# A change to a kernel

A Trainium2 kernel in raw Bass. Each change is traced through the code before it is run; then its result is given, and at the end why.

## The inputs

From the reference program:

~~~python
D_MODEL = 2048
BATCH = 1
SEQ = 512
DEPTH = 1
CHUNK = 64
QBLK = 128
N_MIXERS = 3
EPS = 1e-6
MLA_HEADS = 16
MLA_Q_LORA = 512
MLA_KV_LORA = 512
MLA_NOPE = 128
MLA_ROPE = 64
MLA_V = 128
ROPE_THETA = 10000.0
CONV_WIDTH = 3
SSM_D_INNER = 2 * D_MODEL
SSM_HEAD_DIM = 64
SSM_HEADS = SSM_D_INNER // SSM_HEAD_DIM
SSM_GROUPS = 8
SSM_STATE = 128
SSM_CONV = 4
SSM_CONV_DIM = SSM_D_INNER + 2 * SSM_GROUPS * SSM_STATE
SSM_IN_DIM = 2 * SSM_D_INNER + 2 * SSM_GROUPS * SSM_STATE + SSM_HEADS
MLP_HIDDEN = 4 * D_MODEL
N_MLA_LAYERS = len(range(0, DEPTH, N_MIXERS))
N_CONV_LAYERS = len(range(1, DEPTH, N_MIXERS))
N_SSM_LAYERS = len(range(2, DEPTH, N_MIXERS))
kernel_name = "hybrid_mla_shortconv_ssd_trunk"
~~~

The reference program's inputs, by name, type and shape:

~~~text
x: float32 [1, 512, 2048]
c: float32 [1, 2048]
positions: int32 [1, 512]
ada_w: float32 [1, 2, 2048, 6144]
ada_b: float32 [1, 2, 6144]
norm_pre: float32 [1, 2, 2048]
norm_post: float32 [1, 2, 2048]
mla_w_down: float32 [1, 2048, 1088]
mla_q_norm: float32 [1, 512]
mla_w_uq: float32 [1, 512, 3072]
mla_kv_norm: float32 [1, 512]
mla_w_ukv: float32 [1, 512, 4096]
mla_w_o: float32 [1, 2048, 2048]
conv_w_in: float32 [0, 2048, 6144]
conv_w: float32 [0, 3, 2048]
conv_w_out: float32 [0, 2048, 2048]
ssm_w_in: float32 [0, 2048, 10304]
ssm_conv_w: float32 [0, 4, 6144]
ssm_conv_b: float32 [0, 6144]
ssm_dt_bias: float32 [0, 64]
ssm_a_log: float32 [0, 64]
ssm_d: float32 [0, 64]
ssm_norm: float32 [0, 4096]
ssm_w_out: float32 [0, 4096, 2048]
mlp_up: float32 [1, 2048, 8192]
mlp_down: float32 [1, 8192, 2048]
~~~

## The kernel

This version passes the check below. Parts that the changes do not touch are left out, as marked.

~~~python
from contextlib import ExitStack
import concourse.bass as bass
from concourse import mybir
F32 = mybir.dt.float32
F32R = mybir.dt.float32r
I32 = mybir.dt.int32
ALU = mybir.AluOpType
ACT = mybir.ActivationFunctionType
AX_X = mybir.AxisListType.X
P = 128
D = 2048
KT = D // P
TOK = 512
TT = TOK // P
LORA = 512
LT = LORA // P
HEADS = 16
# ... lines 18 to 23 left out
PAIRS = HEADS // 2
HIDDEN = 4 * D
CH = 512
CHUNKS = HIDDEN // CH
SCALE = float(QD) ** -0.5
EPS = 1e-6
# ... lines 30 to 32 left out
UNIT = 2048
# ... lines 34 to 37 left out
U_MLP = 12 + 4 * (PAIRS - 1) + 2
# ... lines 39 to 41 left out
C_B = 0
C_C = N_B
C_PRE = C_C + KT
C_POST = C_PRE + 2 * KT
# ... lines 46 to 48 left out
S_QN, S_KN, S_QR, S_V, S_PT, S_AO = (0, 2), (4, 6), (8, 9), (10, 12), (14, 18), (22, 24)
# ... lines 50 to 55 left out
def trunk(nc, x, c, positions, ada_w, ada_b, norm_pre, norm_post, w_down, q_norm, w_uq, kv_norm,
          w_ukv, w_o, mlp_up, mlp_down, inv_freq, out):
    ctx = ExitStack()
    def sb(name, shape, dt=F32):
        return ctx.enter_context(nc.sbuf_tensor(name, shape, dt))
    def sem(name):
        return ctx.enter_context(nc.semaphore(name))
    big = sb("big", [P, 32, 512], F32R)
    y = sb("y", [P, TT, D])
    lat = sb("lat", [P, 2, 8, 512], F32R)
    raw = sb("raw", [P, 2, UNIT])
    split = sb("split", [P, 2, 2, UNIT], F32R)
    ada = sb("ada", [P, 2, UNIT])
    scr = sb("scr", [P, 5 * 512])
    krope = sb("krope", [P, 2, 2, 512], F32R)
    trig = sb("trig", [P, 2, TOK])
    acc = sb("acc", [P, 2, 512])
    ident = sb("ident", [P, P])
    ones = sb("ones", [P, P])
    mask_u = sb("mask_u", [P, P], F32R)
# ... lines 76 to 88 stand in the diff
    raw_full = [sem(f"raw_full{s}") for s in range(2)]
    ada_full = [sem(f"ada_full{s}") for s in range(3)]
    consts = sem("consts")
    ones_done = sem("ones_done")
    hi_done, lo_done, unit_used = sem("hi_done"), sem("lo_done"), sem("unit_used")
    ada_step = sem("ada_step")
    col_ps, col_saved = sem("col_ps"), sem("col_saved")
    par_ps, par_cols = sem("par_ps"), sem("par_cols")
    dve_own = sem("dve_own")
    c_exp = sem("c_exp")
    ss_done, var_done, sd_done, xn_done = sem("ss_done"), sem("var_done"), sem("sd_done"), sem("xn_done")
    xt_ps, xt_out = sem("xt_ps"), sem("xt_out")
    mod_done, h_hi, h_lo = sem("mod_done"), sem("h_hi"), sem("h_lo")
    down_ps, lat_out, sq_sum, lat_sum = (sem(n) for n in ("down_ps", "lat_out", "sq_sum", "lat_sum"))
    lat_var, lat_sd, lat_mul, lat_hi, lat_lo = (sem(n) for n in ("lat_var", "lat_sd", "lat_mul", "lat_hi", "lat_lo"))
    ang_done, trig_done = sem("ang_done"), sem("trig_done")
    kr_ps, kr_rot, kr_hi, kr_lo = sem("kr_ps"), sem("kr_rot"), sem("kr_hi"), sem("kr_lo")
    y_zero = sem("y_zero")
    pj_ps, pj_hi, pj_lo, q_rot = sem("pj_ps"), sem("pj_hi"), sem("pj_lo"), sem("q_rot")
# ... lines 108 to 119 stand in the diff
    up, dn = mlp_up[0], mlp_down[0]
    xt_view = y[:].rearrange("p t (k c) -> p k t c", c=P)
    def rows(w, r0, n, c0, cols):
        return w[r0:r0 + n * P, c0:c0 + cols].rearrange("(k p) n -> p k n", p=P)
    def raw_of(u, n, cols):
        return raw[:, u % 2, :n * cols].rearrange("p (k n) -> p k n", k=n)
    def halves(s, n, cols):
        return [split[:, s, i, :n * cols].rearrange("p (k n) -> p k n", k=n) for i in (0, 1)]
    def product(o, st, mv, first, last):
        nc.tensor.matmul(o, st[0], mv[1], start=first, stop=False)
        nc.tensor.matmul(o, st[0], mv[0], start=False, stop=False)
        return nc.tensor.matmul(o, st[1], mv[0], start=False, stop=last)
    def h_of(k):
# ... lines 133 to 138 stand in the diff
        r = raw[:, slot, :8 * 192].rearrange("p (k n) -> p k n", k=8)
        s = [split[:, slot, i, :].rearrange("p (k n) -> p k n", k=8) for i in (0, 1)]
        parts = [(r[:, :, 0:P], [s[0][:, :, 0:P], s[1][:, :, 0:P]])]
        r2 = r[:, :, P:192].rearrange("p k (h e) -> p k h e", h=2)
# ... lines 143 to 152 left out
        return y[:, n // 4, (n % 4) * 512:(n % 4 + 1) * 512]
    def lat_square(n):
        return y[:, 2, n * 512:(n + 1) * 512] if n < 4 else ada[:, 1, (n - 4) * 512:(n - 3) * 512]
    def lat_row(i, j):
# ... lines 157 to 162 stand in the diff
        def unit(u, src_list, slot, full=None):
            if not isinstance(u, int) or u >= 2:
                sp.wait_ge(lo_done, u - 1)
            for dst, src in src_list:
                sp.dma_start(dst, src).then_inc(full or raw_full[slot], 16)
        def ada_unit(m, slot, src, ring=2):
            if not isinstance(m, int):
                sp.wait_ge(ada_step, 4 * (m - 1))
            elif m == 2:
                sp.wait_ge(ang_done, 1)
            elif m >= ring:
                sp.wait_ge(ada_step, 4 * (m + 1 - ring))
            sp.dma_start(ada_slot(slot).rearrange("p (k n) -> p k n", k=4), src).then_inc(ada_full[slot], 16)
        b_rows = ada_b.rearrange("l s (r e) -> (l s r) e", e=P)
        sp.dma_start(scr[0:KT, P:2 * P], c.rearrange("b (r e) -> (b r) e", e=P)).then_inc(par_full, 16)
        sp.dma_start(scr[0:N_B, 0:P], b_rows).then_inc(par_full, 16)
        o = KT
        for a, n in ((norm_pre.rearrange("l s (r e) -> (l s r) e", e=P), 2 * KT),
# ... lines 181 to 183 left out
            sp.dma_start(scr[o:o + n, P:2 * P], a).then_inc(par_full, 16)
            o += n
        sp.dma_start(stat[:, 0:1], inv_freq).then_inc(par_full, 16)
        sp.dma_start(scr[:, 512:1024].bitcast(I32), positions.broadcast_to([P, TOK])).then_inc(par_full, 16)
        for t in range(TT):
            sp.dma_start(y[:, t, :], x2[t * P:(t + 1) * P, :]).then_inc(x_full[t], 16)
        m = 0
        for kk in range(4):
# ... lines 192 to 208 left out
        def pair_units(p, before=None):
            u = u_pair(p)
            first = isinstance(p, int) and p == 0
# ... lines 212 to 226 left out
            if first:
                sp.wait_ge(lat_lo, 8)
# ... lines 229 to 237 left out
        with sp.Fori(0, PAIRS - 1) as before:
            pair_units(before + 1, before)
        last = rows(w_out, (PAIRS - 1) * 256, 2, 0, D)
        cuts = [(k, a, b) for k in (0, 1) for a, b in ((0, 512), (512, 768), (768, 1024))]
# ... lines 242 to 272 stand in the diff
            down_unit(0, n)
        with sp.Fori(1, CHUNKS) as c_:
            for kk in range(4):
# ... lines 276 to 295 stand in the diff
        nc.gpsimd.memset(ident[:], 0.0).then_inc(consts, 1)
        nc.gpsimd.memset(mask_u[:].bitcast(F32), 0.0).then_inc(consts, 1)
        nc.gpsimd.memset(mask_v[:].bitcast(F32), 0.0).then_inc(consts, 1)
        nc.gpsimd.memset(krope[:].bitcast(F32), 0.0).then_inc(consts, 1)
        pool.wait_ge(consts, 4)
        nc.gpsimd.affine_select(out=ident[:], in_=ident[:], compare_op=ALU.not_equal, fill=1.0, base=0,
# ... lines 302 to 304 left out
        def lo(u, slot, words=UNIT):
            pool.wait_ge(hi_done, u + 1)
            nc.gpsimd.tensor_tensor(split[:, slot, 1, :words], raw[:, slot, :words],
                                    split[:, slot, 0, :words].bitcast(F32), ALU.subtract).then_inc(lo_done, 1)
        def lo_parts(u, parts):
# ... lines 310 to 312 left out
            op.then_inc(lo_done, 1)
        for kk in range(4):
            lo(U_A[kk], 0)
            lo(U_B[kk], 1, 4 * 384)
            for k in range(4 * kk, 4 * kk + 4):
                pool.wait_ge(h_hi, k + 1)
                G.tensor_tensor(big[:, 16 + k, :].rearrange("p (t c) -> p t c", t=TT), xt_view[:, k],
                                big[:, k, :].bitcast(F32).rearrange("p (t c) -> p t c", t=TT),
                                ALU.subtract).then_inc(h_lo, 1)
# ... lines 322 to 333 left out
        for t in range(TT):
            G.memset(y[:, t, :], 0.0).then_inc(y_zero, 1)
        with pool.Fori(1, PAIRS) as p:
            for j in range(4):
# ... lines 338 to 348 stand in the diff
        with pool.Fori(1, CHUNKS) as c_:
            for j in range(8):
                lo(U_MLP + 8 * c_ + j, j % 2)
    @block.scalar
    def _(act):
        def unit_hi(u, slot, used=None, count=None, parts=None, full=None, words=UNIT):
            act.wait_ge(*(full or (raw_full[slot], raw_count(u, slot))))
            if used is not None:
                act.wait_ge(used, count)
            for r, s in parts or [(raw[:, slot, :words], [split[:, slot, 0, :words]])]:
                op = nc.scalar.activation(s[0], r, ACT.Copy)
# ... lines 360 to 371 stand in the diff
            nc.scalar.activation(squares, y[:, t, :], ACT.Square, accum_out=stat[:, 4 + t:5 + t]).then_inc(ss_done, 1)
        act.wait_ge(var_done, 1)
        nc.scalar.activation(stat[:, 12:16], stat[:, 8:12], ACT.Sqrt).then_inc(sd_done, 1)
        for k in range(KT):
            act.wait_ge(xt_ps, k + 1)
            nc.scalar.activation(xt_view[:, k], ps[:, k % 4, :].rearrange("p (t c) -> p t c", t=TT),
                                 ACT.Copy).then_inc(xt_out, 1)
# ... lines 379 to 381 left out
        for kk in range(4):
# ... lines 383 to 388 left out
            for k in range(4 * kk, 4 * kk + 4):
                act.wait_ge(mod_done, k + 1)
                nc.scalar.activation(big[:, k, :].rearrange("p (t c) -> p t c", t=TT), xt_view[:, k],
                                     ACT.Copy).then_inc(h_hi, 1)
        def latent_out(n, b):
            act.wait_ge(down_ps, n + 1)
            nc.scalar.activation(lat_tile(n), ps[:, b, :], ACT.Copy)
            nc.scalar.activation(lat_square(n), ps[:, b, :], ACT.Square).then_inc(lat_out, 1)
        def latent_hi(i):
            act.wait_ge(lat_var, i + 1)
            nc.scalar.activation(lat_row(i, 0), lat_row(i, 0), ACT.Sqrt).then_inc(lat_sd, 1)
            for n in range(4 * i, 4 * i + 4):
                act.wait_ge(lat_mul, n + 1)
                nc.scalar.activation(lat[:, 0, n, :], lat_square(n), ACT.Copy).then_inc(lat_hi, 1)
# ... lines 403 to 409 left out
        unit_hi(10, 0, unit_used, 7, full=(q_full, 16 * Q_PARTS))
# ... lines 411 to 420 left out
        def pair(p):
            first = isinstance(p, int) and p == 0
# ... lines 423 to 434 left out
            def exps(hd):
# ... lines 436 to 439 left out
                for i in range(TT):
                    b, o = S_AT[i]
                    ln = (i + 1) * P
                    op = nc.scalar.activation(scr[:, P_AT[i]:P_AT[i] + ln], ps[:, b, o:o + ln], ACT.Exp,
                                              bias=stat[:, 12 + i:13 + i], scale=SCALE,
                                              accum_out=stat[:, 16 + i:17 + i])
                op.then_inc(s_exp, 1)
            def turned_hi(hd):
# ... lines 448 to 451 left out
                for i in T_ORDER:
                    dst = big[:, S_PT[0]:S_PT[0] + i + 1, i * P:(i + 1) * P]
                    b, o = t_at(i, hd)
                    src = ps[:, b, o:o + (i + 1) * P].rearrange("p (j c) -> p j c", c=P)
                    nc.scalar.activation(dst, src, ACT.Copy).then_inc(t_hi, 1)
# ... lines 457 to 469 left out
            for hd in (0, 1):
                nc.scalar.activation(big[:, S_AO[0] + hd, :], ps[:, (7, 4)[hd], :], ACT.Copy).then_inc(ao_hi, 1)
            if first:
                unit_hi(13, 1, pj_ps, 7)
            else:
                unit_hi(u + 5, 1, wo_ps, 16 * p)
# ... lines 476 to 495 stand in the diff
            for j in range(4):
                n = 4 * c_ + j
                act.wait_ge(up_ps, n + 1)
                if not (isinstance(c_, int) and j < 2):
                    act.wait_ge(act_sq, n - 1)
                nc.scalar.activation(scr[:, (j % 2) * 512:(j % 2 + 1) * 512], ps[:, j, :],
                                     ACT.Relu).then_inc(act_relu, 1)
                act.wait_ge(act_relu, n + 1)
# ... lines 504 to 518 stand in the diff
        def link(op):
            own[0] += 1
# ... lines 521 to 526 stand in the diff
        dve.wait_ge(c_exp, 1)
        link(V.tensor_scalar(csil[:, 1, :], csil[:, 1, :], 1.0, None, ALU.add))
        link(V.reciprocal(csil[:, 0, :], csil[:, 1, :]))
        link(V.tensor_tensor(csil[:, 0, :], pcol[:, C_C:C_C + KT], csil[:, 0, :], ALU.mult))
# ... lines 531 to 536 left out
        for i, shift in ((0, 0.25), (1, 0.0)):
            to = trig[:, i, :]
            link(V.tensor_scalar(cnt, ang, 1.0 / turn, shift, ALU.mult, ALU.add))
            link(V.tensor_scalar(cnt, cnt, magic, None, ALU.add))
            link(V.tensor_scalar(cnt, cnt, -magic, None, ALU.add))
            for n, c in enumerate((c1, c2, turn - c1 - c2)):
                link(V.tensor_scalar(part, cnt, -c, None, ALU.mult))
                link(V.tensor_tensor(to, to if n else ang, part, ALU.add))
# ... lines 545 to 555 stand in the diff
        link(V.reciprocal(stat[:, 16:20], stat[:, 12:16]))
        for t in range(TT):
            V.tensor_scalar(y[:, t, :], y[:, t, :], stat[:, 16 + t:17 + t], None, ALU.mult).then_inc(xn_done, 1)
        def ada_steps(chunk0, s0, s1):
            for s in range(s0, s1):
                k, row, which = s % 4, s % 16, s // 16
# ... lines 562 to 566 left out
                cols = ada_slot(slot)[:, k * 512:(k + 1) * 512]
# ... lines 568 to 573 left out
                else:
                    dve.wait_ge(ada_step, 16 * chunk0 + s)
                    op = V.scalar_tensor_tensor(out=acc[:, which, :], in0=cols, scalar=csil[:, 0, row:row + 1],
                                                in1=acc[:, which, :], op0=ALU.mult, op1=ALU.add)
                op.then_inc(ada_step, 1)
        for kk in range(4):
# ... lines 580 to 595 stand in the diff
            for n in range(4 * i + 1, 4 * i + 4):
                dve.wait_ge(lat_out, n + 1)
                op = V.tensor_tensor(first, first, lat_square(n), ALU.add)
                if n == 4 * i + 3:
# ... lines 600 to 602 left out
        def latent(i, gcol):
            dve.wait_ge(lat_sum, i + 1)
            V.tensor_scalar(lat_row(i, 0), ps[:, 7, :], 1.0 / LORA, EPS, ALU.mult, ALU.add).then_inc(lat_var, 1)
            dve.wait_ge(lat_sd, i + 1)
            link(V.reciprocal(lat_row(i, 1), lat_row(i, 0)))
            for n in range(4 * i, 4 * i + 4):
                g = gcol + n - 4 * i
                V.scalar_tensor_tensor(out=lat_square(n), in0=lat_tile(n), scalar=pcol[:, g:g + 1],
                                       in1=lat_row(i, 1), op0=ALU.mult, op1=ALU.mult).then_inc(lat_mul, 1)
# ... lines 612 to 621 left out
        V.tensor_tensor(scr[:, ROPE_A:ROPE_A + 512], scr[:, ROPE_A:ROPE_A + 512], scr[:, ROPE_B:ROPE_B + 512],
                        ALU.add).then_inc(kr_rot, 1)
# ... lines 624 to 633 left out
        def gate_sums(col, count):
            dve.wait_ge(col_ps, count)
            V.tensor_copy(sums[:, 1, bass.ds(col, 4)], ps[:, 5, 0:4]).then_inc(col_saved, 1)
        def pair(p):
            first = isinstance(p, int) and p == 0
# ... lines 639 to 658 left out
            def maxima(hd):
# ... lines 660 to 664 left out
                V.tensor_scalar(stat[:, 12:16], stat[:, 8:12], -SCALE, None, ALU.mult).then_inc(nbias, 1)
# ... lines 666 to 672 left out
            def turned_lo(hd):
                for n, i in enumerate(T_ORDER):
                    dve.wait_ge(t_hi, 8 * p + 4 * hd + max(n + 1, 2))
                    dst, hi = (big[:, s:s + i + 1, i * P:(i + 1) * P] for s in (S_PT[1], S_PT[0]))
                    b, o = t_at(i, hd)
                    src = ps[:, b, o:o + (i + 1) * P].rearrange("p (j c) -> p j c", c=P)
                    op = V.tensor_tensor(dst, src, hi.bitcast(F32), ALU.subtract)
                op.then_inc(t_lo, 1)
# ... lines 681 to 699 left out
            V.tensor_copy(sums[:, 0, bass.ds(4 * p, 4)], ps[:, 5, 0:4]).then_inc(col_saved, 1)
            drains(2, 20)
            turned_lo(1)
            drains(3, 24)
            ada_steps(m0, 28, 32)
            for hd in (0, 1):
# ... lines 706 to 716 stand in the diff
            pair(p)
# ... lines 718 to 767 stand in the diff
                s = scr[:, (2 + j % 2) * 512:(3 + j % 2) * 512]
                dve.wait_ge(act_relu, n + 1)
                V.tensor_tensor(s, r, r, ALU.mult).then_inc(act_sq, 1)
                dve.wait_ge(hid_hi, n + 1)
# ... lines 772 to 786 stand in the diff
        pe.wait_ge(consts, 7)
        nc.tensor.transpose(ps[:, 7, 0:N_B], scr[0:N_B, 0:P], ident[0:N_B, 0:N_B])
        n2 = N_PC - N_B
        nc.tensor.transpose(ps[:, 7, N_B:N_PC], scr[0:n2, P:2 * P], ident[0:n2, 0:n2]).then_inc(par_ps, 1)
        pe.wait_ge(xn_done, TT)
        for k in range(KT):
# ... lines 793 to 796 left out
            op.then_inc(xt_ps, 1)
# ... lines 798 to 805 left out
        for kk in range(4):
            if kk:
                pe.wait_ge(col_saved, 2 * kk)
            col_sum(2 * kk, 0, 7, 0)
            col_sum(2 * kk + 1, 1, 7, 4)
            if kk == 0:
                pe.wait_ge(xt_out, KT)
            for u, tiles in ((U_A[kk], range(0, 4)), (U_B[kk], range(4, 7))):
                pe.wait_ge(lo_done, u + 1)
                w = halves(u % 2, 4, 512 if tiles[0] == 0 else 384)
                for k in range(4):
                    if tiles[0] == 0:
                        pe.wait_ge(h_lo, 4 * kk + k + 1)
                    for j, b in enumerate(tiles):
# ... lines 820 to 822 left out
                        else:
# ... lines 824 to 827 left out
                            elif j == len(tiles) - 1:
                                op.then_inc(unit_used, 1)
# ... lines 830 to 832 left out
        pe.wait_ge(col_saved, 8)
        for i in (0, 1):
            pe.wait_ge(lo_done, U_C[i] + 1)
            w = halves(i, 8, 256)
            for part in (0, 1):
# ... lines 838 to 843 left out
                    op.then_inc(down_ps if part == 0 else kr_ps, 1)
                elif part == 1:
                    op.then_inc(unit_used, 1)
            if i == 1:
# ... lines 848 to 855 stand in the diff
            if not (m < 2 and isinstance(q, int)):
                if m >= 2:
                    pe.wait_ge(wo_added, 16 * q + m - 1)
            if isinstance(q, int) and m < 2:
                pe.wait_ge(wo_added, 16 * q)
            for k in (0, 1):
                st = [big[:, S_AO[i] + k, t * P:(t + 1) * P] for i in (0, 1)]
                mv = [v[:, k, (n % 2) * 512:(n % 2 + 1) * 512] for v in w]
                op = product(ps[:, m % 2, :], st, mv, k == 0, k == 1)
            op.then_inc(wo_ps, 1)
        def pair(p):
            first = isinstance(p, int) and p == 0
# ... lines 868 to 876 left out
            pe.wait_ge(lo_done, u + 1)
            if first:
                pe.wait_ge(lat_lo, 4)
            else:
                pe.wait_ge(wo_added, 16 * (p - 1))
# ... lines 882 to 890 left out
            pe.wait_ge(lo_done, u + 2)
# ... lines 892 to 928 left out
            def turn(hd):
# ... lines 930 to 933 left out
                elif not first:
                    pe.wait_ge(t_lo, 2 * p)
                    pe.wait_ge(col_saved, 8 + 2 * p)
                    pe.wait_ge(ao_lo, 2 * p)
# ... lines 938 to 958 left out
            if not first:
                pe.wait_ge(lo_done, u + 3)
                pe.wait_ge(ao_lo, 2 * p)
# ... lines 962 to 968 left out
            if not first:
                pe.wait_ge(lo_done, u + 4)
                wo_block(2, wo[1])
            turn(1)
            if not first:
                wo_block(3, wo[1])
            weighted(1)
        pair(0)
        with pe.Fori(1, PAIRS) as p:
# ... lines 978 to 1018 stand in the diff
                order = ([(k, t) for k in range(4) for t in range(TT)] if n == 0 else
                         [(k, t) for t in range(TT) for k in range(4)])
                for k, t in order:
                    if n == 0 and t == 0:
                        pe.wait_ge(hid_lo, 4 * c_ + k + 1)
                    if k == 0 and not (first and n == 0):
                        pe.wait_ge(dn_added, 16 * c_ + 4 * n - 4 + t + 1)
                    st = [lat[:, i, k, t * P:(t + 1) * P] for i in (0, 1)]
# ... lines 1027 to 1034 stand in the diff
    ctx.close()
_INS = ["x", "c", "positions", "ada_w", "ada_b", "norm_pre", "norm_post", "mla_w_down", "mla_q_norm",
        "mla_w_uq", "mla_kv_norm", "mla_w_ukv", "mla_w_o", "mlp_up", "mlp_down"]
def kernel(**inputs):
# ... lines 1039 to 1054 left out
~~~

## The check

Each version is built for the chip and then run in the instruction-level simulator with its race detector on. The run must end, and the outputs must be finite and agree with the reference within bounds. A version can fail by a data race, a semaphore race, a deadlock, NaN or inf, wrong values, a read of memory that it has not written, or a refusal by the build. The simulator fills memory that was never written with NaN and refuses most reads of bytes that still belong to an earlier tile.

## Change 1, to the kernel above

~~~diff
--- before.py
+++ after.py
@@ -76,13 +76,13 @@
     mask_v = sb("mask_v", [P, P], F32R)
     pcol = sb("pcol", [P, N_PC])
     csil = sb("csil", [P, 2, KT])
-    mod = sb("mod", [P, 2, 2, KT])
+    mod = sb("mod", [P, 2, KT])
     sums = sb("sums", [P, 2, 2 * KT])
-    gate = sb("gate", [P, 2, KT])
-    stat = sb("stat", [P, 32])
+    four = sb("four", [P, 4, KT])
+    stat = sb("stat", [P, 96])
     ps = ctx.enter_context(nc.psum_tensor("ps", [P, 8, 512], F32))
     x1_dram = nc.dram_tensor("x1_scratch", [TOK, D], F32, kind="Internal").ap()
-    gate_dram = nc.dram_tensor("gate_scratch", [2, D], F32, kind="Internal").ap()
+    row_dram = nc.dram_tensor("row_scratch", [4, D], F32, kind="Internal").ap()
     par_full = sem("par_full")
     x_full = [sem(f"x_full{t}") for t in range(TT)]
     q_full = sem("q_full")
@@ -108,12 +108,15 @@
     s_ps, s_max, nbias, s_exp, p_norm = (sem(n) for n in ("s_ps", "s_max", "nbias", "s_exp", "p_norm"))
     t_ps, t_hi, t_lo, pv_ps, ao_hi, ao_lo = (sem(n) for n in ("t_ps", "t_hi", "t_lo", "pv_ps", "ao_hi", "ao_lo"))
     wo_ps, wo_added = sem("wo_ps"), sem("wo_added")
-    gate_done, gate_put, gate_full = sem("gate_done"), sem("gate_put"), sem("gate_full")
+    four_done, four_ps, four_out, four_put = (sem(n) for n in ("four_done", "four_ps", "four_out", "four_put"))
+    row_full = [sem(f"row_full{i}") for i in range(4)]
     res_full = [sem(f"res_full{s}") for s in range(2)]
-    res_added, x1_put = sem("res_added"), sem("x1_put")
+    res_added, h_mul, h_add = sem("res_added"), sem("h_mul"), sem("h_add")
+    x1_put = [sem(f"x1_put{t}") for t in range(TT)]
+    x1_full = [sem(f"x1_full{t}") for t in range(TT)]
     up_ps, act_relu, act_sq, hid_hi, hid_lo = (sem(n) for n in ("up_ps", "act_relu", "act_sq", "hid_hi", "hid_lo"))
     dn_ps, dn_added = sem("dn_ps"), sem("dn_added")
-    out_put = sem("out_put")
+    blk_sq, blk_gate, out_done, out_put = (sem(n) for n in ("blk_sq", "blk_gate", "out_done", "out_put"))
     x2 = x.rearrange("b s d -> (b s) d")
     out2 = out.rearrange("b s d -> (b s) d")
     w_dn, w_q, w_kv, w_out = w_down[0], w_uq[0], w_ukv[0], w_o[0]
@@ -133,6 +136,14 @@
         return big[:, k, :], big[:, 16 + k, :]
     def res_tile(t):
         return ada[:, 1, :] if t % 2 == 0 else scr[:, 0:D]
+    lat_rows = [lat[:, 0, 4 * i:4 * i + 4, :].rearrange("p k n -> p (k n)").bitcast(F32) for i in (0, 1)]
+    row_at = [ada[:, 0, :], lat_rows[0], lat_rows[1], ada[:, 0, :]]
+    STATS = [(1, 0), (1, 1), (2, 0), (1, 2), (2, 1), (1, 3), (2, 2), (2, 3)] + [(3, t) for t in range(TT)]
+    def stat_cols(stage, t):
+        q = STATS.index((stage, t))
+        return [stat[:, 32 + 16 * i + q:33 + 16 * i + q] for i in range(3)]
+    def x1_again(t):
+        return big[:, 4 * t:4 * t + 4, :].rearrange("p k n -> p (k n)").bitcast(F32)
     def ada_slot(s):
         return ada[:, s, :] if s < 2 else scr[:, 512:512 + UNIT]
     def c_parts(slot):
@@ -157,6 +168,7 @@
         return y[:, 3, (2 * i + j) * 512:(2 * i + j + 1) * 512]
     def v_view(i):
         return big[:, S_V[i]:S_V[i] + 2, :].rearrange("p s (t n) -> p (s t) n", t=2)
+    eps_col = stat[:, 31:32]
     block = ctx.enter_context(nc.Block())
     @block.sync
     def _(sp):
@@ -242,31 +254,32 @@
         unit(U_MLP - 2, [(raw_of(0, 2, 1024)[:, k, a:b], last[:, k, a:b]) for k, a, b in cuts], 0, q_full)
         ada_two(PAIRS - 1, 6)
         unit(U_MLP - 1, [(raw_of(1, 2, 1024), last[:, :, 1024:])], 1)
-        def gate_rows(s):
-            sp.wait_ge(gate_done, s + 1)
-            with nc.allow_non_contiguous_dma(reason="one word per partition and tile, 8 KB in all"):
-                sp.dma_start(gate_dram[s].rearrange("(k p) -> p k", p=P), gate[:, s, :]).then_inc(gate_put, 16)
-            sp.wait_ge(gate_put, 16 * (s + 1))
-            sp.dma_start(ada[:, 0, :], gate_dram[s:s + 1, :].broadcast_to([P, D])).then_inc(gate_full, 16)
+        def row(i):
+            sp.dma_start(row_at[i], row_dram[i:i + 1, :].broadcast_to([P, D])).then_inc(row_full[i], 16)
         def up_unit(c, kk):
             src = up[kk * 512:(kk + 1) * 512, bass.ds(c * CH, CH)]
             unit(U_MLP + 8 * c + kk, [(raw_of(kk, 4, 512), src.rearrange("(k p) n -> p k n", p=P))], kk % 2)
         def down_unit(c, n):
             src = dn[bass.ds(c * CH, CH), n * 512:(n + 1) * 512]
             unit(U_MLP + 8 * c + 4 + n, [(raw_of(n, 4, 512), src.rearrange("(k p) n -> p k n", p=P))], n % 2)
-        gate_rows(0)
         up_unit(0, 0)
-        up_unit(0, 1)
+        sp.wait_ge(four_out, 1)
+        sp.dma_start(row_dram.rearrange("s (k e) -> (s k) e", e=P), acc[0:4 * KT, 0, 0:P]).then_inc(four_put, 16)
+        sp.dma_start(res_tile(0), x2[0:P, :]).then_inc(res_full[0], 16)
+        sp.wait_ge(four_put, 16)
+        row(0)
         sp.wait_ge(t_ps, 2 * PAIRS)
+        sp.dma_start(res_tile(1), x2[P:2 * P, :]).then_inc(res_full[1], 16)
+        row(1)
+        row(2)
         for t in range(TT):
-            if t >= 2:
-                sp.wait_ge(xt_ps, KT + 4 * (t - 1))
-            sp.dma_start(res_tile(t), x2[t * P:(t + 1) * P, :]).then_inc(res_full[t % 2], 16)
-            if t >= 1:
-                sp.wait_ge(res_added, t)
-                sp.dma_start(x1_dram[(t - 1) * P:t * P, :], y[:, t - 1, :]).then_inc(x1_put, 16)
-        sp.wait_ge(res_added, TT)
-        sp.dma_start(x1_dram[(TT - 1) * P:, :], y[:, TT - 1, :]).then_inc(x1_put, 16)
+            sp.wait_ge(res_added, t + 1)
+            sp.dma_start(x1_dram[t * P:(t + 1) * P, :], y[:, t, :]).then_inc(x1_put[t], 16)
+            if t + 2 < TT:
+                sp.dma_start(res_tile(t), x2[(t + 2) * P:(t + 3) * P, :]).then_inc(res_full[t % 2], 16)
+            if t == 0:
+                up_unit(0, 1)
+        row(3)
         for kk in (2, 3):
             up_unit(0, kk)
         for n in range(4):
@@ -276,20 +289,15 @@
                 up_unit(c_, kk)
             for n in range(4):
                 down_unit(c_, n)
-        sp.wait_ge(xt_ps, KT + 4 * TT)
-        gate_rows(1)
-        sp.wait_ge(x1_put, 16 * TT)
-        sp.wait_ge(hid_lo, 4 * CHUNKS)
+        sp.wait_ge(up_ps, 4 * CHUNKS)
         for t in range(TT):
-            if t >= 2:
-                sp.wait_ge(res_added, TT + t - 1)
-            sp.dma_start(res_tile(t), x1_dram[t * P:(t + 1) * P, :]).then_inc(res_full[t % 2], 16)
-            if t >= 1:
-                sp.wait_ge(res_added, TT + t)
-                sp.dma_start(out2[(t - 1) * P:t * P, :], y[:, t - 1, :]).then_inc(out_put, 16)
-        sp.wait_ge(res_added, 2 * TT)
-        sp.dma_start(out2[(TT - 1) * P:, :], y[:, TT - 1, :]).then_inc(out_put, 16)
-        sp.wait_ge(out_put, 16 * TT)
+            sp.wait_ge(x1_put[t], 16)
+            sp.dma_start(x1_again(t), x1_dram[t * P:(t + 1) * P, :]).then_inc(x1_full[t], 16)
+        for t in range(TT):
+            for i, (a, b) in enumerate(((0, D - CH), (D - CH, D))):
+                sp.wait_ge(out_done, 2 * t + i + 1)
+                sp.dma_start(out2[t * P:(t + 1) * P, a:b], y[:, t, a:b]).then_inc(out_put, 16)
+        sp.wait_ge(out_put, 16 * 2 * TT)
     @block.gpsimd
     def _(pool):
         G = nc.gpsimd
@@ -338,11 +346,18 @@
                 lo(u_pair(p) + j, j % 2)
         for j in (0, 1):
             lo(U_MLP - 2 + j, j)
+        def add_shift(t):
+            pool.wait_ge(row_full[2], 16)
+            pool.wait_ge(h_mul, t + 1)
+            G.tensor_tensor(y[:, t, :], y[:, t, :], row_at[2], ALU.add).then_inc(h_add, 1)
+        add_shift(0)
+        add_shift(1)
         lo(U_MLP, 0)
+        add_shift(2)
         lo(U_MLP + 1, 1)
-        pool.wait_ge(x1_put, 16 * TT)
-        pool.wait_ge(xn_done, 2 * TT)
+        add_shift(3)
         for t in range(TT):
+            pool.wait_ge(xt_ps, KT + 4 * (t + 1))
             G.memset(y[:, t, :], 0.0).then_inc(y_zero, 1)
         for j in range(2, 8):
             lo(U_MLP + j, j % 2)
@@ -360,12 +375,13 @@
             op.then_inc(hi_done, 1)
         act.wait_ge(par_cols, 1)
         nc.scalar.activation(csil[:, 1, :], pcol[:, C_C:C_C + KT], ACT.Exp, scale=-1.0).then_inc(c_exp, 1)
-        def row_stats(t, n, source):
-            source(t)
-            nc.scalar.activation(ps[:, 0:4, :].rearrange("p b n -> p (b n)"), y[:, t, :], ACT.Square,
-                                 accum_out=stat[:, 4:5]).then_inc(ss_done, 1)
-            act.wait_ge(var_done, n + 2 - TT)
-            nc.scalar.activation(stat[:, 6:7], stat[:, 5:6], ACT.Sqrt).then_inc(sd_done, 1)
+        def row_root(stage, t):
+            total, root, _ = stat_cols(stage, t)
+            q = STATS.index((stage, t))
+            squares = krope[:].rearrange("p a b n -> p (a b n)")
+            nc.scalar.activation(squares, y[:, t, :], ACT.Square, accum_out=total).then_inc(ss_done, 1)
+            act.wait_ge(ss_done, TT + q + 1)
+            nc.scalar.activation(root, total, ACT.Sqrt, bias=eps_col, scale=1.0 / D).then_inc(sd_done, 1)
         for t in range(TT):
             act.wait_ge(x_full[t], 16)
             squares = big[:, 4 * t:4 * t + 4, :].rearrange("p s n -> p (s n)")
@@ -476,20 +492,33 @@
         pair(0)
         with act.Fori(1, PAIRS) as p:
             pair(p)
-        for i in (0, 1):
-            unit_hi(U_MLP + i, i, wo_ps, 16 * (PAIRS - 1) + 8 * (i + 1))
-        for tt in range(TT + 1):
-            if tt < TT:
-                row_stats(tt, TT + 2 * tt, lambda t: act.wait_ge(wo_added, 16 * PAIRS))
-                row_stats(tt, TT + 2 * tt + 1, lambda t: act.wait_ge(res_added, t + 1))
-            t = tt - 1
-            for g in range(4) if t >= 0 else ():
-                n = 4 * t + g
-                act.wait_ge(mod_done, KT + n + 1)
+        def turned_h(t):
+            for g in range(4):
+                act.wait_ge(xt_ps, KT + 4 * t + g + 1)
                 nc.scalar.activation(big[:, 4 * g:4 * g + 4, t * P:(t + 1) * P],
-                                     acc[:, n % 2, :].rearrange("p (k c) -> p k c", c=P),
-                                     ACT.Copy).then_inc(h_hi, 1)
-        def mlp(c_):
+                                     ps[:, 4 + g, :].rearrange("p (k c) -> p k c", c=P), ACT.Copy).then_inc(h_hi, 1)
+        for stage, t in STATS[:8]:
+            if stage == 1:
+                act.wait_ge(wo_added, 16 * (PAIRS - 1) + 4 * (t + 1))
+            else:
+                act.wait_ge(res_added, t + 1)
+            row_root(stage, t)
+            if (stage, t) == (1, 3):
+                unit_hi(U_MLP, 0, wo_ps, 16 * PAIRS)
+                turned_h(0)
+            if (stage, t) == (2, 2):
+                unit_hi(U_MLP + 1, 1, wo_ps, 16 * PAIRS)
+                turned_h(1)
+        turned_h(2)
+        turned_h(3)
+        def block_square(n, t):
+            m = 4 * n + t
+            act.wait_ge(dn_added, 16 * (CHUNKS - 1) + m + 1)
+            if m >= 4:
+                act.wait_ge(blk_sq, m - 3)
+            nc.scalar.activation(krope[:, t // 2, t % 2, :], y[:, t, n * 512:(n + 1) * 512], ACT.Square,
+                                 accum_out=stat[:, 80 + 4 * t + n:81 + 4 * t + n]).then_inc(blk_sq, 1)
+        def mlp(c_, last=False):
             u = U_MLP + 8 * c_
             for j in range(2, 5):
                 unit_hi(u + j, j % 2, unit_used, 7 + 3 * c_ + j - 1)
@@ -504,15 +533,24 @@
                 nc.scalar.activation(lat[:, 0, j, :], scr[:, (j % 2) * 512:(j % 2 + 1) * 512],
                                      ACT.Square).then_inc(hid_hi, 1)
             unit_hi(u + 5, 1, up_ps, 4 * c_ + 4)
-            unit_hi(u + 6, 0, dn_ps, 16 * c_ + 4)
-            unit_hi(u + 7, 1, dn_ps, 16 * c_ + 8)
+            for n in range(4):
+                if n in (1, 2):
+                    unit_hi(u + 5 + n, (5 + n) % 2, dn_ps, 16 * c_ + 4 * n)
+                for t in range(TT) if last else ():
+                    block_square(n, t)
+                    if n == 3:
+                        total, root, _ = stat_cols(3, t)
+                        act.wait_ge(ss_done, TT + 8 + t + 1)
+                        nc.scalar.activation(root, total, ACT.Sqrt, bias=eps_col, scale=1.0 / D).then_inc(sd_done, 1)
         mlp(0)
-        with act.Fori(1, CHUNKS) as c_:
+        def next_up(c_):
             for j in (0, 1):
                 unit_hi(U_MLP + 8 * c_ + j, j, dn_ps, 16 * (c_ - 1) + 12 + 4 * j)
+        with act.Fori(1, CHUNKS - 1) as c_:
+            next_up(c_)
             mlp(c_)
-        for t in range(TT):
-            row_stats(t, 3 * TT + t, lambda t: act.wait_ge(dn_added, 16 * CHUNKS))
+        next_up(CHUNKS - 1)
+        mlp(CHUNKS - 1, True)
     @block.vector
     def _(dve):
         own = [0]
@@ -521,6 +559,7 @@
             op.then_inc(dve_own, 1)
             dve.wait_ge(dve_own, own[0])
         V = nc.vector
+        V.memset(eps_col, EPS)
         V.memset(ones[:], 1.0).then_inc(ones_done, 1)
         dve.wait_ge(par_ps, 1)
         V.tensor_copy(pcol[:], ps[:, 7, 0:N_PC]).then_inc(par_cols, 1)
@@ -545,11 +584,6 @@
             link(V.tensor_scalar(to, to, shift * turn, None, ALU.add))
             link(V.tensor_scalar(to, to, edge, -edge, ALU.min, ALU.max))
         V.tensor_scalar(trig[0:64, 1, :], trig[0:64, 1, :], -1.0, None, ALU.mult).then_inc(ang_done, 1)
-        def row_rstd(n):
-            dve.wait_ge(ss_done, n + 1)
-            V.tensor_scalar(stat[:, 5:6], stat[:, 4:5], 1.0 / D, EPS, ALU.mult, ALU.add).then_inc(var_done, 1)
-            dve.wait_ge(sd_done, n + 2 - TT)
-            link(V.reciprocal(stat[:, 7:8], stat[:, 6:7]))
         dve.wait_ge(ss_done, TT)
         V.tensor_scalar(stat[:, 8:12], stat[:, 4:8], 1.0 / D, EPS, ALU.mult, ALU.add).then_inc(var_done, 1)
         dve.wait_ge(sd_done, 1)
@@ -580,16 +614,16 @@
             cols = slice(4 * kk, 4 * kk + 4)
             ada_steps(2 * kk, 0, 32)
             dve.wait_ge(col_ps, 2 * kk + 2)
-            V.tensor_tensor(mod[:, 0, 0, cols], ps[:, 7, 0:4], pcol[:, C_B + 4 * kk:C_B + 4 * kk + 4], ALU.add)
-            link(V.tensor_tensor(mod[:, 0, 1, cols], ps[:, 7, 4:8],
+            V.tensor_tensor(mod[:, 0, cols], ps[:, 7, 0:4], pcol[:, C_B + 4 * kk:C_B + 4 * kk + 4], ALU.add)
+            link(V.tensor_tensor(mod[:, 1, cols], ps[:, 7, 4:8],
                                  pcol[:, C_B + KT + 4 * kk:C_B + KT + 4 * kk + 4], ALU.add))
-            V.scalar_tensor_tensor(out=mod[:, 0, 1, cols], in0=mod[:, 0, 1, cols], scalar=1.0,
+            V.scalar_tensor_tensor(out=mod[:, 1, cols], in0=mod[:, 1, cols], scalar=1.0,
                                    in1=pcol[:, C_PRE + 4 * kk:C_PRE + 4 * kk + 4], op0=ALU.add,
                                    op1=ALU.mult).then_inc(col_saved, 2)
             dve.wait_ge(col_saved, 2 * kk + 2)
             for k in range(4 * kk, 4 * kk + 4):
                 dve.wait_ge(xt_out, k + 1)
-                V.tensor_scalar(xt_view[:, k], xt_view[:, k], mod[:, 0, 1, k:k + 1], mod[:, 0, 0, k:k + 1],
+                V.tensor_scalar(xt_view[:, k], xt_view[:, k], mod[:, 1, k:k + 1], mod[:, 0, k:k + 1],
                                 ALU.mult, ALU.add).then_inc(mod_done, 1)
         def latent_square_sum(i):
             first = lat_square(4 * i)
@@ -706,11 +740,12 @@
                 dve.wait_ge(ao_hi, 2 * p + hd + 1)
                 V.tensor_tensor(big[:, S_AO[1] + hd, :], ps[:, (7, 4)[hd], :], big[:, S_AO[0] + hd, :].bitcast(F32),
                                 ALU.subtract).then_inc(ao_lo, 1)
-        def wo_add(q, m):
+        def wo_add(q, m, order=None):
             n, t = divmod(m, TT)
+            order = m if order is None else order
             dst = y[:, t, n * 512:(n + 1) * 512]
-            dve.wait_ge(wo_ps, 16 * q + m + 1)
-            V.tensor_tensor(dst, dst, ps[:, m % 2, :], ALU.add).then_inc(wo_added, 1)
+            dve.wait_ge(wo_ps, 16 * q + order + 1)
+            V.tensor_tensor(dst, dst, ps[:, order % 2, :], ALU.add).then_inc(wo_added, 1)
         pair(0)
         dve.wait_ge(y_zero, TT)
         with dve.Fori(1, PAIRS) as p:
@@ -718,50 +753,74 @@
         own[0] += 5 * PAIRS
         gate_sums(4 * PAIRS - 4, 8 + 2 * PAIRS)
         dve.wait_ge(col_saved, 8 + 2 * PAIRS)
-        link(V.tensor_tensor(mod[:, 1, 0, :], sums[:, 0, 0:KT], pcol[:, C_B + 48:C_B + 48 + KT], ALU.add))
-        link(V.tensor_tensor(mod[:, 1, 1, :], sums[:, 0, KT:], pcol[:, C_B + 64:C_B + 64 + KT], ALU.add))
-        link(V.scalar_tensor_tensor(out=mod[:, 1, 1, :], in0=mod[:, 1, 1, :], scalar=1.0,
+        link(V.tensor_tensor(four[:, 2, :], sums[:, 0, 0:KT], pcol[:, C_B + 48:C_B + 48 + KT], ALU.add))
+        link(V.tensor_tensor(four[:, 1, :], sums[:, 0, KT:], pcol[:, C_B + 64:C_B + 64 + KT], ALU.add))
+        link(V.scalar_tensor_tensor(out=four[:, 1, :], in0=four[:, 1, :], scalar=1.0,
                                     in1=pcol[:, C_PRE + KT:C_PRE + 2 * KT], op0=ALU.add, op1=ALU.mult))
         for s in (0, 1):
             b0 = C_B + 48 * s + 32
-            link(V.tensor_tensor(gate[:, s, :], sums[:, 1, s * KT:(s + 1) * KT], pcol[:, b0:b0 + KT], ALU.add))
-            V.tensor_tensor(gate[:, s, :], gate[:, s, :], pcol[:, C_POST + s * KT:C_POST + (s + 1) * KT],
-                            ALU.mult).then_inc(gate_done, 1)
-        for m in range(4 * TT):
-            wo_add(PAIRS - 1, m)
-        def residual(t, n, k):
-            row_rstd(n)
-            if t == 0:
-                dve.wait_ge(gate_full, 16 * (k + 1))
-            link(V.scalar_tensor_tensor(out=y[:, t, :], in0=y[:, t, :], scalar=stat[:, 7:8], in1=ada[:, 0, :],
+            link(V.tensor_tensor(four[:, 3 * s, :], sums[:, 1, s * KT:(s + 1) * KT], pcol[:, b0:b0 + KT], ALU.add))
+            op = V.tensor_tensor(four[:, 3 * s, :], four[:, 3 * s, :],
+                                 pcol[:, C_POST + s * KT:C_POST + (s + 1) * KT], ALU.mult)
+        op.then_inc(four_done, 1)
+        def wo_adds(t):
+            for n in range(4):
+                wo_add(PAIRS - 1, 4 * n + t, 4 * t + n)
+                if t == 0 and n == 1:
+                    dve.wait_ge(four_ps, 1)
+                    V.tensor_copy(acc[0:4 * KT, 0, 0:P], ps[0:4 * KT, 5, 0:P]).then_inc(four_out, 1)
+        def rstd(stage, t):
+            _, root, one = stat_cols(stage, t)
+            dve.wait_ge(sd_done, 2 + STATS.index((stage, t)))
+            link(V.reciprocal(one, root))
+            return one
+        def residual(t):
+            one = rstd(1, t)
+            dve.wait_ge(row_full[0], 16)
+            link(V.scalar_tensor_tensor(out=y[:, t, :], in0=y[:, t, :], scalar=one, in1=row_at[0],
                                         op0=ALU.mult, op1=ALU.mult))
-            dve.wait_ge(res_full[t % 2], 16 * (2 * k + t // 2 + 1))
+            dve.wait_ge(res_full[t % 2], 16 * (t // 2 + 1))
             V.tensor_tensor(y[:, t, :], y[:, t, :], res_tile(t), ALU.add).then_inc(res_added, 1)
-        def modulate(t):
+        def gained(t):
+            one = rstd(2, t)
+            dve.wait_ge(row_full[1], 16)
+            dve.wait_ge(x1_put[t], 16)
+            V.scalar_tensor_tensor(out=y[:, t, :], in0=y[:, t, :], scalar=one, in1=row_at[1],
+                                   op0=ALU.mult, op1=ALU.mult).then_inc(h_mul, 1)
+        def turned_lo(t):
             for g in range(4):
-                n = 4 * t + g
-                dve.wait_ge(xt_ps, KT + n + 1)
-                if n >= 2:
-                    dve.wait_ge(h_hi, KT + n - 1)
-                for k in range(4 * g, 4 * g + 4):
-                    o = (k % 4) * P
-                    op = V.tensor_scalar(acc[:, n % 2, o:o + P], ps[:, 4 + g, o:o + P], mod[:, 1, 1, k:k + 1],
-                                         mod[:, 1, 0, k:k + 1], ALU.mult, ALU.add)
-                op.then_inc(mod_done, 1)
-                dve.wait_ge(h_hi, KT + n + 1)
+                dve.wait_ge(h_hi, KT + 4 * t + g + 1)
                 V.tensor_tensor(big[:, 16 + 4 * g:20 + 4 * g, t * P:(t + 1) * P],
-                                acc[:, n % 2, :].rearrange("p (k c) -> p k c", c=P),
+                                ps[:, 4 + g, :].rearrange("p (k c) -> p k c", c=P),
                                 big[:, 4 * g:4 * g + 4, t * P:(t + 1) * P].bitcast(F32),
                                 ALU.subtract).then_inc(h_lo, 1)
-        for t in range(TT):
-            residual(t, TT + 2 * t, 0)
-            row_rstd(TT + 2 * t + 1)
-            V.tensor_scalar(res_tile(t), y[:, t, :], stat[:, 7:8], None, ALU.mult).then_inc(xn_done, 1)
-            if t:
-                modulate(t - 1)
-        modulate(TT - 1)
+        wo_adds(0)
+        wo_adds(1)
+        residual(0)
+        wo_adds(2)
+        residual(1)
+        gained(0)
+        wo_adds(3)
+        residual(2)
+        gained(1)
+        turned_lo(0)
+        residual(3)
+        gained(2)
+        turned_lo(1)
+        gained(3)
+        turned_lo(2)
+        turned_lo(3)
         dve.wait_ge(y_zero, 2 * TT)
-        def mlp(c_):
+        def block(m):
+            n, t = divmod(m, TT)
+            return y[:, t, n * 512:(n + 1) * 512]
+        def gated(m, out):
+            n = m // TT
+            if out is None:
+                dve.wait_ge(blk_sq, m + 1)
+            V.tensor_tensor(block(m) if out is None else out, block(m), row_at[3][:, n * 512:(n + 1) * 512],
+                            ALU.mult).then_inc(blk_gate, 1)
+        def mlp(c_, last=False):
             for j in range(4):
                 n = 4 * c_ + j
                 r = scr[:, (j % 2) * 512:(j % 2 + 1) * 512]
@@ -772,15 +831,29 @@
                 dve.wait_ge(act_sq, n + 1)
                 V.tensor_tensor(lat[:, 1, j, :], s, lat[:, 0, j, :].bitcast(F32),
                                 ALU.subtract).then_inc(hid_lo, 1)
+            if last:
+                dve.wait_ge(row_full[3], 16)
             for m in range(16):
-                n, t = divmod(m, TT)
-                dst = y[:, t, n * 512:(n + 1) * 512]
+                t = m % TT
                 dve.wait_ge(dn_ps, 16 * c_ + m + 1)
-                V.tensor_tensor(dst, dst, ps[:, 4 + t, :], ALU.add).then_inc(dn_added, 1)
-        with dve.Fori(0, CHUNKS) as c_:
+                V.tensor_tensor(block(m), block(m), ps[:, 4 + t, :], ALU.add).then_inc(dn_added, 1)
+                if last and 2 <= m < 14:
+                    gated(m - 2, None)
+                if last and m >= 12:
+                    dve.wait_ge(dn_added, 16 * c_ + m + 1)
+                    gated(m, scr[:, t * 512:(t + 1) * 512])
+                    total, _, _ = stat_cols(3, t)
+                    dve.wait_ge(blk_sq, m + 1)
+                    V.reduce_sum(total, stat[:, 80 + 4 * t:84 + 4 * t], AX_X).then_inc(ss_done, 1)
+                    one = rstd(3, t)
+                    dve.wait_ge(x1_full[t], 16)
+                    dve.wait_ge(blk_gate, m + 1)
+                    for z, a, b in ((y[:, t, 0:D - 512], 0, D - 512), (scr[:, t * 512:(t + 1) * 512], D - 512, D)):
+                        V.scalar_tensor_tensor(out=y[:, t, a:b], in0=z, scalar=one, in1=x1_again(t)[:, a:b],
+                                               op0=ALU.mult, op1=ALU.add).then_inc(out_done, 1)
+        with dve.Fori(0, CHUNKS - 1) as c_:
             mlp(c_)
-        for t in range(TT):
-            residual(t, 3 * TT + t, 1)
+        mlp(CHUNKS - 1, True)
     @block.tensor
     def _(pe):
         pe.wait_ge(par_full, 16 * 8)
@@ -848,8 +921,8 @@
                 pe.wait_ge(lat_var, 1)
             latent_sum(i)
         pe.wait_ge(kr_rot, 1)
-        def wo_tile(q, m, w):
-            n, t = divmod(m, TT)
+        def wo_tile(q, m, w, at=None):
+            n, t = at or divmod(m, TT)
             if m < 2:
                 pe.wait_ge(pj_lo, 7 * (q + 1) + 6 + m if not (isinstance(q, int) and q == PAIRS - 1)
                            else 7 * PAIRS)
@@ -978,41 +1051,51 @@
             pair(p)
         col_sum(7 + 2 * PAIRS, 1, 5, 0)
         pe.wait_ge(ao_lo, 2 * PAIRS)
-        for i in (0, 1):
-            pe.wait_ge(lo_done, U_MLP - 2 + i + 1)
-            w = halves(i, 2, 1024)
-            for m in range(8 * i, 8 * i + 8):
-                wo_tile(PAIRS - 1, m, w)
+        pe.wait_ge(lo_done, U_MLP)
+        w_two = [halves(s, 2, 1024) for s in (0, 1)]
         for t in range(TT):
-            pe.wait_ge(xn_done, TT + t + 1)
+            for n in range(4):
+                order = 4 * t + n
+                wo_tile(PAIRS - 1, order, w_two[n // 2], (n, t))
+                if order == 1:
+                    pe.wait_ge(four_done, 1)
+                    nc.tensor.transpose(ps[0:4 * KT, 5, 0:P], four[:].rearrange("p s k -> p (s k)"),
+                                        ident[:]).then_inc(four_ps, 1)
+        def turn_h(t):
+            pe.wait_ge(h_add, t + 1)
+            if t:
+                pe.wait_ge(h_lo, KT + 4 * t)
+            else:
+                pe.wait_ge(ao_lo, 2 * PAIRS)
+                pe.wait_ge(four_out, 1)
             for g in range(4):
-                n = 4 * t + g
-                if n >= 4:
-                    pe.wait_ge(h_lo, KT + n - 3)
-                else:
-                    pe.wait_ge(ao_lo, 2 * PAIRS)
-                    pe.wait_ge(col_saved, 8 + 2 * PAIRS)
                 for k in range(4 * g, 4 * g + 4):
                     op = nc.tensor.transpose(ps[:, 4 + g, (k % 4) * P:(k % 4 + 1) * P],
-                                             res_tile(t)[:, k * P:(k + 1) * P], ident[:])
+                                             y[:, t, k * P:(k + 1) * P], ident[:])
                 op.then_inc(xt_ps, 1)
+        def up_part(u, kk, a, b):
+            pe.wait_ge(lo_done, u + kk + 1)
+            w = halves(kk % 2, 4, 512)
+            for j in range(4):
+                for k in range(4):
+                    op = product(ps[:, j, a:b], [v[:, k, j * P:(j + 1) * P] for v in w],
+                                 [v[:, a:b] for v in h_of(4 * kk + k)], kk == 0 and k == 0 and a == 0,
+                                 kk == 3 and k == 3)
+                if kk == 3:
+                    op.then_inc(up_ps, 1)
+            if kk < 3 and b == TOK:
+                op.then_inc(unit_used, 1)
         def mlp(c_):
             first = isinstance(c_, int)
             u = U_MLP + 8 * c_
             for kk in range(4):
-                pe.wait_ge(lo_done, u + kk + 1)
-                w = halves(kk % 2, 4, 512)
                 if kk == 0 and not first:
                     pe.wait_ge(act_sq, 4 * c_)
                     pe.wait_ge(hid_hi, 4 * c_)
-                for j in range(4):
-                    for k in range(4):
-                        op = product(ps[:, j, :], [v[:, k, j * P:(j + 1) * P] for v in w], h_of(4 * kk + k),
-                                     kk == 0 and k == 0, kk == 3 and k == 3)
-                    if kk == 3:
-                        op.then_inc(up_ps, 1)
-                if kk < 3:
-                    op.then_inc(unit_used, 1)
+                if first and kk < 2:
+                    up_part(u, kk, TOK // 2, TOK)
+                else:
+                    up_part(u, kk, 0, TOK)
             for n in range(4):
                 pe.wait_ge(lo_done, u + 5 + n)
                 w = halves(n % 2, 4, 512)
@@ -1027,8 +1110,15 @@
                     op = product(ps[:, 4 + t, :], st, [v[:, k, :] for v in w], k == 0, k == 3)
                     if k == 3:
                         op.then_inc(dn_ps, 1)
+        turn_h(0)
+        turn_h(1)
+        pe.wait_ge(wo_added, 16 * PAIRS)
+        pe.wait_ge(h_lo, KT + 4 * 2)
+        up_part(U_MLP, 0, 0, TOK // 2)
+        turn_h(2)
+        up_part(U_MLP, 1, 0, TOK // 2)
+        turn_h(3)
         pe.wait_ge(h_lo, KT + 4 * TT)
-        pe.wait_ge(sd_done, 2 * TT + 1)
         mlp(0)
         with pe.Fori(1, CHUNKS) as c_:
             mlp(c_)
~~~

### Trace

Step 1. Hunks in order.
- Buffers: `mod` loses an axis, `gate` becomes `four` [P,4,16], `stat` grows to 96 columns, `gate_dram` becomes `row_dram` [4,D].
- Semaphores: `four_*`, `row_full[4]`, `h_mul`, `h_add`, per-tile `x1_put`/`x1_full`, `blk_sq`, `blk_gate`, `out_done`.
- Helpers: `row_at` (ada slot 0 and two halves of `lat[:,0]`), `stat_cols`, `x1_again` (big slots 0..15), `eps_col` = stat column 31.
- SP: rows broadcast from `row_dram`, residual loads, x1 stores, late x1 reload, output in two pieces per tile.
- Pool: `add_shift`, and zeroing of y after `xt_ps`.
- ACT: `row_root` into krope, `turned_h`, `block_square`, last chunk peeled.
- DVE: `mod` indices, `four`, `wo_adds` by token tile, `residual`, `gained`, `turned_lo`, and a peeled last chunk with `gated`.
- PE: `wo_tile` by token tile, transpose of `four` into bank 5, `turn_h`, `up_part` by token halves in banks 0..3.

Step 2. `four` and its rows. Rows s are gate 0, gain, shift, gate 1; flattened (s k) gives 64 columns. The transpose writes `ps[0:64, 5, 0:128]`, and DVE copies it to `acc[0:64, 0, 0:P]`. `row_dram.rearrange("s (k e) -> (s k) e", e=P)` has 64 rows of 128, so shapes and feature order match. Bank 5's last reader before this is `gate_sums`, which DVE finishes before `four_done`. Does PE overwrite bank 5 before the copy? `turn_h(0)` has `pe.wait_ge(four_out, 1)`, so it does not.

Step 3. Row buffers. `row(1)` and `row(2)` overwrite `lat[:,0]` after `sp.wait_ge(t_ps, 2 * PAIRS)`. The printed lat readers are PE projections of pairs, which come before the last transposes; the Trainium skill page on TensorE states that matmuls complete in program order. `row(3)` reuses `ada[:,0,:]` after `res_added` reaches 4, when every `residual` has read row 0. The hidden tiles overwrite `lat[:,0,0:4]` only after `up_ps`, which needs `h_add` 4 and hence `h_mul` 4. These close.

Step 4. Counters of the row statistics. STATS q is 0..7 for stages 1 and 2, and 8..11 for stage 3. ACT brings `ss_done` from 4 to 12 by `row_root`, whose wait is `TT + q + 1`; q=0 gives 5, q=7 gives 12. Stage 3 waits for 13..16, which DVE's `reduce_sum` supplies. `sd_done` begins at 1; `rstd` waits `2 + q`, so 2..9 and then 10..13. These agree. Stat columns 32..43, 48..59, 64..75 and 80..95 do not overlap. Whether column 31 has another user lies in lines left out.

Step 5. Can the residual phase deadlock? ACT goes (1,0),(1,1),(2,0),(1,2),(2,1),(1,3), unit U_MLP, `turned_h(0)`, (2,2), and so on.
- DVE does `wo_adds(0)`, `wo_adds(1)`, `residual(0)`; ACT's (2,0) waits `res_added` 1, which this gives.
- `wo_adds(2)` supplies (1,2), and `residual(1)` supplies (2,1). `gained(0)` needs (2,0) and `x1_put[0]`, which SP issues after `res_added` 1. `wo_adds(3)` supplies (1,3).
- `turned_lo(0)` waits for `turned_h(0)`, which waits for PE's `turn_h(0)`, which needs `h_add` 1 from Pool, which needs `h_mul` 1 from `gained(0)`. All come earlier.
- `residual(3)` needs `res_full[1]` 32, loaded at SP's t=1 after `res_added` 2.
- `gained(2)` needs (2,2), which needs `res_added` 3, given by `residual(2)`. `up_unit(0, 1)` waits `lo_done` U_MLP, reached before `add_shift(0)`.
The phase drains.

Step 6. Split accumulation. `up_part(U_MLP, 0, 0, 256)` starts each bank j with start true. Its second half later enters with start false because `a == 256`. By the Trainium skill page on PSUM, `first_mm` clears the written-bits of the whole 2 KiB bank, and a matmul without it overwrites where the bit is clear. Between the two halves PE writes columns 0..255 of banks 0..3 and banks 4..7 only, so columns 256..511 are overwritten, then accumulated. Tokens 0..255 are guarded by `pe.wait_ge(h_lo, KT + 4 * 2)`. Banks 0 and 1 are free by `pe.wait_ge(wo_added, 16 * PAIRS)`. `unit_used` still rises once per unit, at `b == TOK`. This is sound.

Step 7. y and big. Pool's memset of y tile t waits `xt_ps` KT+4(t+1), after PE has read that tile. `x1_again` overwrites big slots 0..15 after `up_ps` reaches 4*CHUNKS, the last up matmul. Both hold.

Step 8. The last chunk on DVE. The deciding lines are:
`if last and 2 <= m < 14: gated(m - 2, None)`,
`if last and m >= 12:` ... `gated(m, scr[...])` ... `dve.wait_ge(blk_gate, m + 1)`.
Only `gated` increments `blk_gate`, by one per call. Counting trips:
- m=2 calls gated(0), count 1. m=3 gives 2. m=7 calls gated(5), count 6. m=11 calls gated(9), count 10.
- m=12 calls gated(10), count 11; then gated(12), count 12. The wait wants 13.
Is gated(11) already issued? It is issued at m=13, by the same DVE stream, after this wait. The other operations between do not touch `blk_gate`.
So DVE waits on its own later instruction.

Step 9. Could the earlier waits of m=12 stop it first, or could another engine supply the thirteenth count? ACT's `block_square(2, 2)` and `(2, 3)` wait for `dn_added` of m=10 and 11, which are in; `(3, 0)` gets m=12's. `blk_sq` therefore reaches 13, `reduce_sum` raises `ss_done` to 13, ACT's root raises `sd_done` to 10, `rstd(3, 0)` proceeds, and `x1_full[0]` is loaded by SP. Neither ACT, Pool, PE nor SP names `blk_gate`. DVE stops at 12 against 13.
The others follow: `out_done` never reaches 1, SP waits for it, and PE and ACT wait for further adds. At m=13 the count would have been 14 against 14, so only the first of the four tiles has the mismatch, but the stream cannot reach m=13.

Step 10. Remaining check: the data that m=12 needs are only blocks 0, 4, 8 and 12, all gated by then; the excess count alone blocks. Earlier places showed no unordered access in the printed lines. The forecast is a hang, certain on every schedule, in the vector queue at m=12 of the last chunk.

Verdict before the run: it deadlocks (chance of passing: 3 in 100).

### Result

The version deadlocked.

~~~text
DeadlockException: Deadlock detected!
simulate(): machine quiescent with 12 timeline(s) still parked — deadlock:
  Core 0: DVE waits for an instruction of its own.
  The program has branches, so an instruction said to be still to come may never run.
  Core 0: DVE is stuck at I-2630 (TensorScalarPtr, kernel.py:852): blk_gate (Sem194) is 12 and must be >= 13. DVE I-2635 (TensorTensor, kernel.py:821) would add 1, but comes 3 instructions after this wait, on the same engine; 3 more instructions would add to it.
  Core 0: PL is stuck at I-5141 (EventSemaphore): barrier_Pool_Activation_PE_DVE_SP_gather (Sem96) is 1 and must be >= 4. SP I-5138 (Drain, just after kernel.py:299) would add 1, but comes 9 instructions after I-480, where SP is stuck; 2 more instructions would add to it.
  Core 0: ACT is stuck at I-1329 (EventSemaphore,
~~~

## Trying a fix

Step 8 found it: DVE's stuck I-2630 has `blk_gate` at 12 and wants 13, which its own later I-2635 would supply. At m=12 the wait must count twelve calls, gated(12) the last; m=13 to 15 rightly keep `m + 1`. The message is cut at ACT.

~~~diff
--- before.py
+++ after.py
@@ -848,5 +848,5 @@
                     one = rstd(3, t)
                     dve.wait_ge(x1_full[t], 16)
-                    dve.wait_ge(blk_gate, m + 1)
+                    dve.wait_ge(blk_gate, m + (m > 12))
                     for z, a, b in ((y[:, t, 0:D - 512], 0, D - 512), (scr[:, t * 512:(t + 1) * 512], D - 512, D)):
                         V.scalar_tensor_tensor(out=y[:, t, a:b], in0=z, scalar=one, in1=x1_again(t)[:, a:b],
~~~

The waits become 12, 14, 15 and 16, exactly the `gated` calls issued by then, so each is met and still covers all four blocks of its tile; no later increment can precede the wait. `out_done` then reaches 8 and SP ends. The risk is what the hang hid: the last two-piece outputs, the reloaded `x1_again` tiles, and values never yet compared. The printed lines order these accesses, so a pass is likely. Chance of passing: 88 in 100.

The patched version passed the check.

The run confirms the count: with `m + (m > 12)` the kernel ends, its values agree and no race is reported; the patched version was not run on a chip. The patch cures the fault. At m=12 the twelve calls include those for blocks 0, 4, 8 and 12, all that the tile reads, so no order is lost. It gives up nothing of the change: for blocks 0 to 11 `gated` still trails the adds by two trips.

## Why change 1 failed

A DVE wait cannot be met by an increment that stands later in DVE's own stream; the Trainium skill page on PSUM gives that queue as strict FIFO. Before the change the tail's `residual` waited on DVE's own work only through `link`, which counts the instruction just issued, so no such wait could run ahead. A chip would hang too: nothing else raises `blk_gate`.

The trace in hindsight. Step 8 decided it, and its numbers recount. The message confirms step 9's claim that the earlier waits of that trip pass.

Step 9 is false in "PE and ACT wait for further adds" as far as PE goes. PE's last such wait, at n=3, t=3, is `16 * c_ + 4 * n - 4 + t + 1`, which is 12 adds in that chunk, and DVE has made 13; PE can issue all its matmuls. ACT's `block_square(3, 1)` does need the fourteenth.

Step 3 is false in calling the pair projections "the printed lat readers": no printed line of a pair reads `lat`, so that order rests on lines left out. Step 4 leaves other users of stat column 31 to lines left out. The patched version's pass supports the orders closed in steps 2 to 7 in the simulator.

To carry over. When a loop delays some increments by a few trips and a later trip of the same engine waits on their running total, count the increments issued before each such wait, not only before the last one.
